# Short-convolution output stage: how the residual is rejoined, and how the block sums of the next weights are built

A Trainium2 kernel in Tile, reviewed for correctness before it was run.

## The reference

~~~python
import math
import jax, jax.numpy as jnp
from jax import lax
import numpy as np
D_MODEL = 1024
BATCH = 1
SEQ = 512
DEPTH = 2
DEC_BATCH = 1
DEC_SEQ = 256
PAST_LEN = 128
N_MIXERS = 2
N_ATTN_LAYERS = (DEPTH + 1) // 2
N_CONV_LAYERS = DEPTH // 2
HEAD_DIM = 64
N_HEADS = D_MODEL // HEAD_DIM
N_KV_HEADS = N_HEADS // 4
Q_PER_KV = N_HEADS // N_KV_HEADS
WINDOW = 128
BLOCK = 128
N_BUCKETS = 32
MAX_DISTANCE = 128
CONV_WIDTH = 3
D_FF = 4 * D_MODEL
PLE_DIM = 256
EPS = 1e-6
NEG_INF = -1e30
kernel_name = "hybrid_swa_shortconv_encoder"
def rms_norm(x, g):
    xf = x.astype(jnp.float32)
    y = xf * lax.rsqrt(jnp.mean(xf * xf, axis=-1, keepdims=True) + EPS)
    return (y * g.astype(jnp.float32)).astype(x.dtype)
def t5_bucket(rel):
    half = N_BUCKETS // 2
    max_exact = half // 2
    ret = jnp.where(rel > 0, half, 0)
    n = jnp.abs(rel)
    nf = jnp.maximum(n, 1).astype(jnp.float32)
    large = max_exact + (jnp.log(nf / max_exact) / math.log(MAX_DISTANCE / max_exact)
                         * (half - max_exact)).astype(jnp.int32)
    large = jnp.minimum(large, half - 1)
    return ret + jnp.where(n < max_exact, n, large)
def band_geometry(rel_bias):
    rel = (jnp.arange(3 * BLOCK)[None, :] - BLOCK) - jnp.arange(BLOCK)[:, None]
    in_window = jnp.abs(rel) <= WINDOW
    bias = rel_bias[t5_bucket(rel)].astype(jnp.float32)
    bias = jnp.transpose(bias, (2, 0, 1)).reshape(N_KV_HEADS, Q_PER_KV, BLOCK, 3 * BLOCK)
    return bias, in_window
def window_attention(h, w_qkv, w_o, sink, band_bias, in_window):
    b, s, _ = h.shape
    nb = s // BLOCK
    qkv = h @ w_qkv
    nq = N_HEADS * HEAD_DIM
    nk = N_KV_HEADS * HEAD_DIM
    q = qkv[..., :nq].reshape(b, nb, BLOCK, N_KV_HEADS, Q_PER_KV, HEAD_DIM)
    k = qkv[..., nq:nq + nk].reshape(b, s, N_KV_HEADS, HEAD_DIM)
    v = qkv[..., nq + nk:].reshape(b, s, N_KV_HEADS, HEAD_DIM)
    pad = ((0, 0), (BLOCK, BLOCK), (0, 0), (0, 0))
    kp = jnp.pad(k, pad)
    vp = jnp.pad(v, pad)
    sink_logit = sink.astype(jnp.float32).reshape(1, N_KV_HEADS, Q_PER_KV, 1, 1)
    scale = HEAD_DIM ** -0.5
    def block_fn(n):
        qb = lax.dynamic_index_in_dim(q, n, axis=1, keepdims=False)
        kb = lax.dynamic_slice_in_dim(kp, n * BLOCK, 3 * BLOCK, axis=1)
        vb = lax.dynamic_slice_in_dim(vp, n * BLOCK, 3 * BLOCK, axis=1)
        key_pos = n * BLOCK - BLOCK + jnp.arange(3 * BLOCK)
        valid = in_window & ((key_pos >= 0) & (key_pos < s))[None, :]
        logits = jnp.einsum('bqgrd,bkgd->bgrqk', qb, kb,
                            preferred_element_type=jnp.float32) * scale + band_bias
        logits = jnp.where(valid, logits, NEG_INF)
        m = jnp.maximum(jnp.max(logits, axis=-1, keepdims=True), sink_logit)
        pexp = jnp.exp(logits - m)
        denom = jnp.sum(pexp, axis=-1, keepdims=True) + jnp.exp(sink_logit - m)
        probs = (pexp / denom).astype(vb.dtype)
        return jnp.einsum('bgrqk,bkgd->bqgrd', probs, vb)
    out = lax.map(block_fn, jnp.arange(nb))
    out = jnp.moveaxis(out, 0, 1).reshape(b, s, nq)
    return out @ w_o
def short_conv(h, w_in, conv_w, w_out):
    s = h.shape[1]
    b_gate, c_gate, u = jnp.split(h @ w_in, 3, axis=-1)
    z = c_gate * u
    half = CONV_WIDTH // 2
    zp = jnp.pad(z, ((0, 0), (half, half), (0, 0)))
    conv = zp[:, 0:s] * conv_w[0]
    for t in range(1, CONV_WIDTH):
        conv = conv + zp[:, t:t + s] * conv_w[t]
    return (b_gate * conv) @ w_out
def trunk(x, p, rel_bias, attn_w_qkv, attn_w_o, attn_sink, conv_w_in, conv_w, conv_w_out,
          mlp_w_up, mlp_w_down, ple_w_gate, ple_w_proj, norm_mix, norm_mlp, norm_ple, final_norm):
    band_bias, in_window = band_geometry(rel_bias)
    for i in range(DEPTH):
        j = i // N_MIXERS
        h = rms_norm(x, norm_mix[i])
        if i % N_MIXERS == 0:
            x = x + window_attention(h, attn_w_qkv[j], attn_w_o[j], attn_sink[j], band_bias, in_window)
        else:
            x = x + short_conv(h, conv_w_in[j], conv_w[j], conv_w_out[j])
        h = rms_norm(x, norm_mlp[i])
        x = x + jnp.square(jax.nn.relu(h @ mlp_w_up[i])) @ mlp_w_down[i]
        gate = jax.nn.sigmoid(rms_norm(x, norm_ple[i]) @ ple_w_gate[i])
        x = x + (p[i] @ ple_w_proj[i]) * gate
    return rms_norm(x, final_norm)
def setup_inputs(seed: int = 0) -> dict:
    key = jax.random.key(seed)
    ks = jax.random.split(key, 20)
    f32 = jnp.float32
    D = D_MODEL
    qkv_w = (N_HEADS + 2 * N_KV_HEADS) * HEAD_DIM
    def nrm(k, shape, scale):
        return jax.random.normal(k, shape, f32) * scale
    return {
        "x_prompt": nrm(ks[0], (BATCH, SEQ, D), 1.0),
        "x_sample": nrm(ks[1], (DEC_BATCH, DEC_SEQ, D), 1.0),
        "p_prompt": nrm(ks[2], (DEPTH, BATCH, SEQ, PLE_DIM), 1.0),
        "p_sample": nrm(ks[3], (DEPTH, DEC_BATCH, DEC_SEQ, PLE_DIM), 1.0),
        "rel_bias": nrm(ks[4], (N_BUCKETS, N_HEADS), 0.3),
        "attn_w_qkv": nrm(ks[5], (N_ATTN_LAYERS, D, qkv_w), D ** -0.5),
        "attn_w_o": nrm(ks[6], (N_ATTN_LAYERS, N_HEADS * HEAD_DIM, D), (N_HEADS * HEAD_DIM) ** -0.5),
        "attn_sink": nrm(ks[7], (N_ATTN_LAYERS, N_HEADS), 0.5),
        "conv_w_in": nrm(ks[8], (N_CONV_LAYERS, D, 3 * D), D ** -0.5),
        "conv_w": nrm(ks[9], (N_CONV_LAYERS, CONV_WIDTH, D), CONV_WIDTH ** -0.5),
        "conv_w_out": nrm(ks[10], (N_CONV_LAYERS, D, D), D ** -0.5),
        "mlp_w_up": nrm(ks[11], (DEPTH, D, D_FF), D ** -0.5),
        "mlp_w_down": nrm(ks[12], (DEPTH, D_FF, D), D_FF ** -0.5),
        "ple_w_gate": nrm(ks[13], (DEPTH, D, D), D ** -0.5),
        "ple_w_proj": nrm(ks[14], (DEPTH, PLE_DIM, D), PLE_DIM ** -0.5),
        "norm_mix": 1.0 + nrm(ks[15], (DEPTH, D), 0.05),
        "norm_mlp": 1.0 + nrm(ks[16], (DEPTH, D), 0.05),
        "norm_ple": 1.0 + nrm(ks[17], (DEPTH, D), 0.05),
        "final_norm": 1.0 + nrm(ks[18], (D,), 0.05),
    }
def reference(x_prompt, x_sample, p_prompt, p_sample, rel_bias, attn_w_qkv, attn_w_o, attn_sink,
              conv_w_in, conv_w, conv_w_out, mlp_w_up, mlp_w_down, ple_w_gate, ple_w_proj,
              norm_mix, norm_mlp, norm_ple, final_norm):
    y_prompt = trunk(x_prompt, p_prompt, rel_bias, attn_w_qkv, attn_w_o, attn_sink, conv_w_in, conv_w,
                     conv_w_out, mlp_w_up, mlp_w_down, ple_w_gate, ple_w_proj,
                     norm_mix, norm_mlp, norm_ple, final_norm)
    y_sample = trunk(x_sample, p_sample, rel_bias, attn_w_qkv, attn_w_o, attn_sink, conv_w_in, conv_w,
                     conv_w_out, mlp_w_up, mlp_w_down, ple_w_gate, ple_w_proj,
                     norm_mix, norm_mlp, norm_ple, final_norm)
    return (y_prompt, y_sample)
_drawn_inputs = setup_inputs
def setup_inputs(seed=0):
    import zlib
    import numpy as np
    out = dict(_drawn_inputs(seed))
    spreads = {}
    factors = {'attn_sink': 54.835, 'norm_ple': 6.243}
    for name, (base, spread) in spreads.items():
        noise = np.random.default_rng([zlib.crc32(name.encode()), seed]).standard_normal(out[name].shape)
        drawn = base * np.exp(spread * noise) if base else spread * noise
        out[name] = __import__('jax').numpy.asarray(drawn.astype(out[name].dtype))
    for name, factor in factors.items():
        out[name] = (out[name] * factor).astype(out[name].dtype)
    return out
~~~

## The kernel before

This version passed the check below.

Parts that the change does not touch are left out, as marked.

~~~python
import heapq
import random
import sys
import types
from contextlib import ExitStack, contextmanager
import numpy as np
import concourse.bass as bass
import concourse.tile as tile
from concourse import mybir
from concourse._compat import with_exitstack
from concourse.masks import make_identity
F32 = mybir.dt.float32
F32R = mybir.dt.float32r
BF16 = mybir.dt.bfloat16
AF = mybir.ActivationFunctionType
ALU = mybir.AluOpType
PSUM = bass.MemoryType.PSUM
DRAM = bass.MemoryType.DRAM
ENGINES = [getattr(mybir.EngineType, e) for e in ("Activation", "PE", "DVE", "SP", "Pool")]
P = 128
D = 1024
KB = D // P
SEQS = (512, 256)
T = sum(SEQS)
HEADS, KV, HD = 16, 4, 64
REP = HEADS // KV
FF = 4096
EPS = 1e-6
NEG = -1e30
CH = 1024
BM, BS, BO, BT, BL = 1, 3, 1, 2, 5
NA = 2
WARM = 9
URGENT = 10.0
SOON = 30.0
LATER = 8.0
KEEP = 25.0
FG = 4
NG = FF // (FG * P)
H = T // 2
RESIDUAL = 100
SKEW = 512
ROWS = 32
EXP_LN = "natural_log_exp_and_others"
BACC = dict(dynamic_dma_scratch_size=512)
# ... lines 46 to 53 left out
class View:
# ... lines 55 to 84 left out
    def real(self):
        t = self.tile.tile()
# ... lines 87 to 109 left out
class Recorder:
    SEM, PIPE = 0.06, 2.6
    ROUNDS = 24
# ... lines 113 to 120 left out
    def begin(self, **behind):
        self.on, self.behind = True, behind
    def new(self, tag, bufs, make, shape, dt):
        ring = self.rings.setdefault(tag, [])
        t = Tile(make, shape, dt, (ring[-1] if ring else None, ring[-bufs] if len(ring) >= bufs else None))
        ring.append(t)
        if not self.on:
            self.names[t.tile().tensor.name] = t
# ... lines 129 to 186 left out
    def add(self, engine, what, run, outs, ins, line, table=None):
# ... lines 188 to 213 left out
        for ap in outs:
            self.touch(op, ap, True)
        if self.also is not None:
            op.pre[self.also] = True
        if table is not None:
            if self.tables[1] is not None:
# ... lines 220 to 232 left out
    def end(self):
        self.on, self.closed = False, True
        ops = self.ops
        for i, o in enumerate(ops):
# ... lines 237 to 359 left out
class Engine:
    def __init__(self, record, real, name):
        self.record, self.real, self.name = record, real, name
    def __getattr__(self, what):
# ... lines 364 to 367 left out
        def call(*args, **kw):
# ... lines 369 to 374 left out
            if self.name == "ACT":
# ... lines 376 to 380 left out
                elif names[0] == AF.Sigmoid:
                    table = "sigmoid"
            if self.name == "PE" and not kw.get("start", True):
                ins = [*ins, outs[0]]
            line = sys._getframe(1).f_lineno
# ... lines 386 to 388 left out
def trunk_kernel(ctx: ExitStack, tc: tile.TileContext, a: dict, out: bass.AP):
# ... lines 390 to 395 left out
    const = ctx.enter_context(tc.tile_pool(name="const", bufs=1))
    main = ctx.enter_context(tc.tile_pool(name="main", bufs=1))
    slots = ctx.enter_context(tc.tile_pool(name="slots", bufs=1))
    wp = ctx.enter_context(tc.tile_pool(name="wp", bufs=2))
    stat = ctx.enter_context(tc.tile_pool(name="stat", bufs=1))
    dram = ctx.enter_context(tc.tile_pool(name="dram", bufs=1, space=DRAM))
    tmp, turn, shift = None, 0, 0
    vec = const.tile([P, 7 * KB + 3 * KB], F32, name="vec")
# ... lines 404 to 407 left out
    sink = const.tile([P, HEADS], F32, name="sink")
    nsink = const.tile([P, HEADS], F32, name="nsink")
    ident = const.tile([P, P], F32, name="ident")
    make_identity(nc, ident[:])
    sparks = const.tile([P, P], BF16, name="sparks")
    dve.memset(sparks[:], 1.0)
    ones32 = const.tile([P, P], F32, name="ones32")
    dve.memset(ones32[:], 1.0)
    ones = const.tile([P, P], F32R, name="ones")
    dve.tensor_copy(ones[:], ones32[:])
    eps = const.tile([P, 1], F32, name="eps")
# ... lines 419 to 423 left out
    def home(source, n, dt, tag, name, bufs=1):
        def make():
            return source.tile([P, n], dt, tag=tag, name=name, bufs=bufs)
# ... lines 427 to 440 left out
    BANKS = {"A": 4, "C": 2, "B": 2}
    RINGS = {"A": ("S", "S", "S", "O"), "C": ("PT", "PT"), "B": ("mm0", "mm1")}
    PB = {"mm0": 1, "mm1": 1, "S": BS, "O": BO, "PT": BT}
# ... lines 444 to 456 left out
    def pieces(ps):
        return [(t, H * i, H * i + H) for i, t in enumerate(ps)]
    def group2(ps, terms, first=True, last=True):
        n = len(terms)
        for i, (wh, wl, xh, xl) in enumerate(terms):
# ... lines 462 to 486 left out
    def big(name, dt=F32):
        nonlocal turn
        if more is None:
            return tmp.tile([P, T], dt, tag="t", name=name)
# ... lines 491 to 499 left out
    class Norm:
# ... lines 501 to 514 left out
        def square(self, m, xb):
            if not self.begun:
                self.begun = True
                if self.aplace is None:
                    self.acc = home(stat, T, F32, "rstd", f"acc_{self.name}")[:]
# ... lines 520 to 526 left out
        def temp(self, name, dt=F32):
            if more is not None:
                return big(name, dt)[:, : self.n]
            return tmp.tile([P, T], dt, tag="n", name=name, bufs=3)[:, : self.n]
# ... lines 531 to 536 left out
        def table(self):
            if not self.ready:
                with record.issue_after(self.last):
                    act.preload_act_table_set(EXP_LN)
            self.ready = True
        def sum_squares(self, psum, also=None, parts=None, tag=None):
            n = self.n
# ... lines 544 to 549 left out
            if more is None:
                t = psum.tile([P, 1024], F32, tag="mm", name="ss")
# ... lines 552 to 587 left out
    class Norm7(Norm):
# ... lines 589 to 615 left out
        def combine(self, m):
            sums = Sums(None, None, [self.apart.pop(0) for _ in range(4)], self.xs, m)
            def copied(name, m):
                q = big("q")
                setattr(sums, name, q)
                act.activation(q[:], x(m), AF.Copy, scale=gain(self.i, m))
            return [
                lambda: copied("q1", m),
                lambda: copied("q2", m + KB // 2),
                *sums.steps(),
            ]
    class Sums:
# ... lines 628 to 676 left out
    def sum_places():
        return [home(more, CH, F32, f"sum{i}", "sum") for i in range(2)]
    def gathered(src1, src2):
        half, other = slice(0, 512), slice(512, CH)
        a, b = sum_places()
# ... lines 682 to 686 left out
    class Weights7:
        def __init__(self, src1, src2, sums=None):
            self.moved = sums is not None
            self.raw = [fetch(src1), fetch(src2)]
            self.w, self.parts, self.due, self.apart = {}, {}, set(), None
            self.s = sums or sum_places()
        def closing(self, place, others):
            c, t = slice(3 * P, 4 * P), slot(place, "closing")
# ... lines 695 to 719 left out
        def sums32(self):
# ... lines 721 to 724 left out
            dve.tensor_tensor(a[:, 512:], a[:, :512], r2[:, 512:], ALU.add)
        def sums14(self, part=None):
            if self.moved:
                return
            (r1, r2), (a, b) = self.raw, self.s
            if part != 1:
                dve.tensor_tensor(b[:, :512], r2[:, :512], r2[:, 512:], ALU.add)
            if part != 0:
                dve.tensor_tensor(b[:, 512:], r1[:, 512:], a[:, 512:], ALU.add)
        def high(self, group):
# ... lines 735 to 763 left out
        GROUPS = {
# ... lines 765 to 770 left out
    def product7(ps, w, key, xs, start, step=P, col=0):
# ... lines 772 to 775 left out
        for i, (a, b) in enumerate(terms):
            pe.matmul(ps, lhsT=a, rhs=b, start=start and i == 0, stop=i == len(terms) - 1, skip_group_check=True)
    def product_apart(ps, w, key, xs):
        if w.apart is None:
# ... lines 780 to 784 left out
        for i, (a, b) in enumerate(terms):
            pe.matmul(ps, lhsT=a, rhs=b, start=False, stop=i == len(terms) - 1, skip_group_check=True)
    pj = [dram.tile([KB, P, n], F32, name=f"pj{l}") for l, n in enumerate((T, SEQS[0]))]
    xp = dram.tile([KB, P, T], F32, name="xp")
    pjt = dram.tile([SEQS[1] // P, P, D // 2], F32, name="pjt")
# ... lines 790 to 794 left out
    class Plan:
        LATE = 6.0
        LANES = 8
        PASSES, GUARD, AHEAD, MIXED = 8, 1.0, 1.0, 1.2
        SEEDS, SPREAD, TRIALS = 1, 1.0, 8
        OWN = {"PE": 0.0, "ACT": 0.13, "DVE": 0.12, "POOL": 0.1, "SP": 0.0}
        OTHER = {"PE": 0.22, "ACT": 0.15, "DVE": 0.14, "POOL": 0.3, "SP": 0.1}
# ... lines 802 to 995 left out
    MM = {512: 0.2275, 384: 0.1743, 256: 0.12}
    psum = ctx.enter_context(tc.tile_pool(name="ps", bufs=1, space=PSUM))
    def mixer_attention():
        nonlocal tmp
        s1 = ExitStack()
        ap = s1.enter_context(tc.tile_pool(name="attn", bufs=2))
        tmp = s1.enter_context(tc.tile_pool(name="tmpA", bufs=3))
        odd = s1.enter_context(tc.tile_pool(name="odd", bufs=2))
        KHI, KLO, QS = (0, 1, 4, 8), (2, 3, 5, 9), (6, 7, 14, 15, 10, 11, 12, 13)
        W0 = SEQS[0]
        LW = 3 * P + 1
# ... lines 1007 to 1009 left out
        def bank(tag, name="mm"):
            return new(tag, PB[tag], lambda: psum.tile([P, 512], F32, tag=tag, name=name, bufs=PB[tag]))
        def temp(tag, name, dt=F32):
            return new(tag, 3, lambda: tmp.tile([P, T], dt, tag=tag, name=name, bufs=3))
# ... lines 1014 to 1026 left out
        def fetched(src):
            n = src.shape[1]
            raw = new("wraw", 3, lambda: wp.tile([P, CH], F32, name="wraw", bufs=3))
# ... lines 1030 to 1033 left out
        def pair_tiles():
            box = new("w", 2, None)
            box.make = lambda: [wp.tile([P, CH], F32R, name=n, bufs=2) for n in ("whi", "wlo")]
# ... lines 1037 to 1099 left out
        def pair(j, name, dt=F32):
            return new(f"x{j}", 1, lambda: main.tile([P, 2, T], dt, tag=f"x{j}", name=name))
        warm = bank("O", "warm")
        ET = mybir.EngineType
        copies = P // HEADS
        rbs = temp("n", "rbs", F32R)
        ohr = new("bias", 4, lambda: ap.tile([P, SKEW], F32R, tag="bias", name="ohr", bufs=4))
        oh = new("bias", 4, lambda: ap.tile([ROWS + 1, HEADS + SKEW], F32, tag="bias", name="oh", bufs=4))
        p0 = [temp("t", "p") for _ in range(2)]
        w0 = new("wraw", 3, lambda: wp.tile([P, CH], F32, name="wraw", bufs=3))
# ... lines 1110 to 1134 left out
        def dummy(n):
            def run():
                for _ in range(n):
                    pe.matmul(
                        warm.t[:].rearrange("p (a n) -> p a n", a=4), lhsT=sparks[:],
                        rhs=sparks[:, None, :].broadcast_to([P, 4, P]), start=True, stop=True,
                    )
            return run
# ... lines 1143 to 1217 left out
        stores = {}
        def projected(l, m, w, part, t, tags, vector):
            ops = []
            for ps, o, n, last in halves(w, part, tags, m % 4 * P, l == 0):
                def run(ps=ps, o=o, n=n):
                    dst, src = t.t[:, o : o + n], ps.t[:, :n]
# ... lines 1224 to 1230 left out
        HT = (("mm0", "mm1"), ("PT", "PT"), ("S", "S"))
        xs, acc, sqs = [], place(0, "acc", F32), []
        for m in range(KB):
            t = new("L", BL, lambda: odd.tile([P, 2 * LW], F32, tag="L", name="L", bufs=BL)[:, :T])
# ... lines 1235 to 1255 left out
        skew = dram.tile([P, ROWS // copies, SKEW], F32, name="skew")
# ... lines 1257 to 1278 left out
        r = new("rstd", 1, lambda: stat.tile([P, T], F32, tag="rstd", name="rstd_mix0"))
        rstd = first(r, "DVE", V(T), lambda: dve.scalar_tensor_tensor(
            r.t[:], v.t[:], 1.5, y.t[:], ALU.add, ALU.mult), [newton], [v.key, y.key])
        rc = new("rc", 1, lambda: odd.tile([P, T // P], F32, name="rc", bufs=1))
# ... lines 1283 to 1304 left out
        def keys(c, ps, tag):
            parts = scaled(ps, temp(tag, "kt"), False, tag)
            for j in range(2):
                g = 2 * c + j
                for kept, places, (part, ready) in ((khh, KHI, parts[0]), (kll, KLO, parts[1])):
                    dst = kept[g] = place(places[g], "kk")
                    dst.ready = []
                    for i in range(2):
                        def ends(dst=dst, part=part, i=i, j=j):
                            return (
                                dst.t[64 * i : 64 * i + 64, :].bitcast(F32),
                                part.t[64 * j : 64 * j + 64, :].bitcast(F32),
                            )
                        dst.ready.append(dma(dst, ends, 196608, [ready], [part.key] + ([dst.key] if i else []), rate=215e3))
        def queries(c, w, tags, tag):
            parts = scaled(halves(w, xs, tags), temp(tag, "qt"), True, tag)
            for j in range(2):
                h = 2 * c + j
                dst = qst[h] = place(QS[h % 8], "q")
                dst.ready = []
                for i, (part, ready) in enumerate(parts):
                    def ends(dst=dst, part=part, i=i, j=j):
                        return (
                            dst.t[64 * i : 64 * i + 64, :].bitcast(F32),
                            part.t[64 * j : 64 * j + 64, :].bitcast(F32),
                        )
                    dst.ready.append(dma(dst, ends, 196608, [ready], [part.key] + ([dst.key] if i else []), rate=215e3))
        wq = [prepared(fetched(a["w_q"][0]), KB)]
        skewed = dma(
# ... lines 1334 to 1352 left out
        vv = ap.tile([P, T // P, KV, 2, HD], F32R, name="vv", bufs=1)
# ... lines 1354 to 1380 left out
        def load_bias(g):
            biases[g] = []
            for hp in range(2):
                b = new("bias", 4, lambda: ap.tile([P, 2, 384], F32, name="bias", bufs=4))
# ... lines 1385 to 1396 left out
        def attend(g, n, lo_blk, hi_blk):
# ... lines 1398 to 1402 left out
            mn = new("mn", 2, lambda: odd.tile([P, REP], F32, name="mn"))
            sm = new("sm", 2, lambda: odd.tile([P, REP], F32, name="sm"))
            lg, sums = [], []
            for h in range(REP):
                hp, j = divmod(h, 2)
                H_ = REP * g + h
                if j == 0:
                    L = new("L", BL, lambda: odd.tile([P, 2 * LW], F32, tag="L", name="L", bufs=BL).rearrange(
# ... lines 1411 to 1414 left out
                L = lg[hp]
                S = bank("S", "S")
                def score(S=S, H_=H_):
                    q = qst[H_].t[:, n * P : (n + 1) * P]
                    kk = slice(k0 * P, k0 * P + w)
                    pe.matmul(S.t[:, :w], lhsT=q, rhs=khh_[g].t[:, kk], start=True, stop=False)
                    pe.matmul(S.t[:, :w], lhsT=q, rhs=kll_[g].t[:, kk], start=False, stop=True)
                s = first(S, "PE", 0.24 if nk == 2 else 0.35, score,
                          [qst[H_].ready, khh[g].ready, kll[g].ready], [qst[H_].key, khh[g].key, kll[g].key])
# ... lines 1424 to 1435 left out
                e = first(sm, *args, [mn.key, L.key]) if h == 0 else op(*args, [sm.key, mn.key, L.key])
                sums.append(e)
            rs = op("DVE", 0.09, lambda: dve.reciprocal(sm.t[:], sm.t[:]), [sums], [sm.key])
            normed = []
            for h in range(REP):
# ... lines 1441 to 1448 left out
            O = bank("O", "O")
            last = None
            for b in range(nk):
# ... lines 1452 to 1460 left out
                ph = new("ph", 2, lambda: ap.tile([P, 512], F32R, name="ph", bufs=2))
                pl = new("pl", 2, lambda: ap.tile([P, 512], F32R, name="pl", bufs=2))
                hi = first(ph, "ACT", A(512), lambda ph=ph, pt=pt: act.activation(ph.t[:], pt.t[:], AF.Copy), [t], [pt.key])
                lo = first(pl, "DVE", V(512), lambda ph=ph, pl=pl, pt=pt: dve.tensor_tensor(
                    pl.t[:], pt.t[:], ph.t[:].bitcast(F32), ALU.subtract), [hi], [pt.key, ph.key])
                def pv(b=b, part=None, i=0):
                    vb = vv[:, k0 + b, g, :, :].rearrange("p a d -> p (a d)")
                    pe.matmul(O.t[:], lhsT=vb, rhs=part.t[:], start=b == 0 and i == 0, stop=b == nk - 1 and i == 1)
                for i, (part, ready) in enumerate(((ph, hi), (pl, lo))):
                    run = lambda b=b, part=part, i=i, pv=pv: pv(b, part, i)
                    if last is None:
                        last = first(O, "PE", 0.2275, run, [ready, vready[k0 + b]], [part.key])
                    else:
                        last = op("PE", 0.2275, run, [ready, last, vready[k0 + b]], [O.key, part.key])
            ot = new("ot", 1, lambda: ap.tile([64, 512], F32, name="ot", bufs=1))
            o_ = first(ot, "ACT", A(512), lambda: act.activation(ot.t[:], O.t[64:128, :], AF.Copy), [last], [O.key])
# ... lines 1477 to 1576 left out
    more = ctx.enter_context(tc.tile_pool(name="more", bufs=1))
    tmp = ctx.enter_context(tc.tile_pool(name="tmpB", bufs=1))
# ... lines 1579 to 1589 left out
    PAIRED = [m + i for m in range(KB // 2) for i in (0, KB // 2)]
    def up_chunk(l, u):
        f = 4 * (u // 2) + u % 2
        return Weights7(a["up"][l, f], a["up"][l, f + 2])
    def run(steps, n=None):
        for _ in range(len(steps) if n is None else n):
# ... lines 1596 to 1601 left out
    def first_chunk(sources, norm, early, moved):
        w, sums = [], [None]
        def behind(i):
            if i == 3 and moved:
                sums[0] = gathered(*sources)
            if i == 6:
                w.append(Weights7(*sources, sums=sums[0]))
            if i == 7:
                begun(w[0])
# ... lines 1611 to 1613 left out
    ET = mybir.EngineType
    def second_inputs(norm, places):
        part = [], []
        ws, sums = [], []
        def behind(i):
            if i < 2:
                raw = fetch(a["p"][1, :, i, :])
                hi, lo = (slot(places[2 * i + p], "p1") for p in range(2))
                split(hi[:], lo[:], raw[:, :T])
                part[0].append(hi[:])
                part[1].append(lo[:])
            elif i == 3:
                ws.append(weight(a["proj"][1, 1], 2))
            elif i == 5:
                ws.append(Weights7(a["up"][0, 0], a["up"][0, 2], sums))
            if i == 2:
                sums.extend(gathered(a["up"][0, 0], a["up"][0, 2]))
            if i % 2 and i // 2 < KB // 2 - (norm.x12 is not None):
                run(norm.combine(i // 2))
        def product(m):
            ps = bank("AACCBB"[m], "pj")
            (hi, lo), s0 = ws[0], SEQS[0]
            for k in range(2):
                if m < KB // 2:
                    c, t = slice(m * P, m * P + P), slice(0, s0)
                    terms = [(w[:, c], x[:, t]) for w, x in ((hi[k], part[0][k]), (hi[k], part[1][k]), (lo[k], part[0][k]))]
                else:
                    t = slice(s0 + (m - KB // 2) * P, s0 + (m - KB // 2 + 1) * P)
                    terms = [(x[:, t], w) for w, x in ((hi[k], part[0][k]), (hi[k], part[1][k]), (lo[k], part[0][k]))]
                for j, (a_, b_) in enumerate(terms):
                    pe.matmul(ps[:], lhsT=a_, rhs=b_, start=k == 0 and j == 0, stop=k == 1 and j == 2)
# ... lines 1645 to 1659 left out
    def seven_parts(w, xs, make, then, opened, late, out, apart=False, closing=None):
# ... lines 1661 to 1665 left out
        v = make()
        more7 = isinstance(v, Weights7)
        a = bank("A", "a")[:, :H]
        product7(a, w, "w11", xs, True)
        if opened:
            opened()
# ... lines 1672 to 1677 left out
        b = bank("B", "b")[:, :H]
        product7(b, w, "s3", xs, True)
        p = big("p")[:, :H]
        act.activation(p, b, AF.Copy)
# ... lines 1682 to 1716 left out
    def mlp(l, norm, nxt, w, places, early, spare, product=None, follow=None, closing=None):
# ... lines 1718 to 1781 left out
        class Squares:
# ... lines 1783 to 1790 left out
            def y12(self, a):
                rectified(self.y1, a, H, T, ALU.max)
        def up(u, w, make, then):
            out = Squares()
            v = seven_parts(w, xs, make, then, None if u else rooted, late, out, closing=None if u else closing)
            pend.extend(acts_of(u, out.y1, out.y2, (out.y2, out.y1)))
            return v
        def down(g, h, w, make, then):
# ... lines 1799 to 1820 left out
            a = [bank("A", "a")[:, :H] for _ in range(2)]
            products(a, "w11", True)
            c = copies("C", a)
            lull()
            if v:
                v.sums32()
            b = [bank("B", "b")[:, :H] for _ in range(2)]
            products(b, "s3", True)
            p = big("p")
            for i in range(2):
# ... lines 1831 to 1884 left out
            return v
        ups = [(up, u) for u in range(2 * NG)]
        jobs = ups[:2]
        for g in range(NG - 1):
# ... lines 1889 to 1893 left out
        with record.as_written({ET.Activation, ET.PE, ET.DVE}):
            if product:
                ahead(norm, product, w, places[3:5] + places[6:7] + places[12:])
            for i, (job, *args) in enumerate(jobs):
                def make():
# ... lines 1899 to 1901 left out
                    if what is not down:
                        return up_chunk(l, *n)
                    k = (KB // 2) * n[0] + 2 * n[1]
                    return Weights7(a_down[k], a_down[k + 1])
                a_down = a["down"][l]
                w = job(*args, w, make, None)
# ... lines 1908 to 1946 left out
    def last_stage(norm, full, rest, prs, kept, accs):
# ... lines 1948 to 1950 left out
        NT = s1 // P
        BLOCK = slice(0, 4 * P), slice(4 * P, 6 * P), slice(6 * P, D)
# ... lines 1953 to 1977 left out
        def chunk(raw):
# ... lines 1979 to 1982 left out
            return w, [h, l]
        def product(ps, n, cost, terms, o=0, prev=None, begin=True, end=True):
            for i, (wt, xt) in enumerate(terms):
                def run(i=i, wt=wt, xt=xt):
# ... lines 1987 to 2006 left out
        def root(acc, keys, added, n, tag, sets, r):
            ah, al, v = temp("n", "ah", F32R), temp("n", "al", F32R), temp("n", "v")
            h = first(ah, "ACT", A(n), lambda: act.activation(ah.t[:, :n], acc(), AF.Copy), [added], keys)
            l = first(al, "DVE", V(n), lambda: dve.tensor_tensor(
                al.t[:, :n], acc(), ah.t[:, :n].bitcast(F32), ALU.subtract), [h], [ah.key, *keys])
            sums, vs = [], []
            for o, e in ((0, s0), (s0, T))[: 1 + (n > s0)]:
                b = ps(tag, "ss")
                def run(b=b, o=o, e=e):
                    for i, z in enumerate((ah, al)):
                        pe.matmul(b.t[:, : e - o], lhsT=ones[:], rhs=z.t[:, o:e], start=i == 0, stop=i == 1)
                sums.append((b, o, e, first(b, "PE", 2 * MM[e - o], run, [h, l], [ah.key, al.key])))
                sums[-1][3].bonus = SOON
                vs.append(either(o)(v, "DVE", V(e - o), lambda b=b, o=o, e=e: dve.tensor_scalar(
                    v.t[:, o:e], b.t[:, : e - o], 1.0 / D, EPS, ALU.mult, ALU.add), [sums[-1][3]], [b.key] + [v.key] * (o > 0)))
            ln, y = temp("n", "ln"), temp("n", "y")
            def logs():
                y.t = y.make()
                for b, o, e, _ in sums:
                    act.activation(ln.t[:, o:e], b.t[:, : e - o], AF.Ln, scale=1.0 / D, bias=eps[:])
                act.activation(y.t[:, :n], ln.t[:, :n], AF.Exp, scale=-0.5)
                act.activation(ln.t[:, :n], y.t[:, :n], AF.Square)
            y.op = e = first(ln, "ACT", 3 * A(n) + 0.3 + 1.28 * sets, logs, [y.free, *[z[3] for z in sums]],
                             [y.key, *[z[0].key for z in sums]])
            if y.ahead is not None:
                e.behind.append(y.ahead.op)
# ... lines 2033 to 2079 left out
        KO = (2, 3, 4, 5, 6, 7, 0, 1)
# ... lines 2081 to 2157 left out
        SS, ST = 4, 10
# ... lines 2159 to 2269 left out
                    hi, lo = t[:, :H], t[:, H:]
                    act.activation(hi, y[:, o : o + H], AF.Copy)
                    dve.tensor_tensor(lo, y[:, o : o + H], hi.bitcast(F32), ALU.subtract)
                    self.xs[k][self.m] = hi, lo
        def split2(self):
            hi, lo = (slot(i, "yh") for i in self.places["x2"])
            act.activation(hi[:], self.q2[:], AF.Copy)
            dve.tensor_tensor(lo[:], self.q2[:], hi[:].bitcast(F32), ALU.subtract)
            self.keep((hi, lo), ("x21", "x22"))
        def high(self, i):
            q = (self.q1, self.q2)[i]
            t = [slot(k, "t7") for k in self.places["t"][i]]
            act.activation(t[0][:], q[:], AF.Copy)
            self.keep(t, (("t1", "t3"), ("t4", "t2"))[i])
            self.t = self.t + [t] if i else [t]
    class Joined:
        def __init__(self, c):
            self.one, self.two, self.moved = x(c), x(c + KB // 2), c in BY_DMA
        def y22(self, a, p):
            t = self.two
            if self.moved:
                dve.scalar_tensor_tensor(t[:, H:], a, -1.0, p, ALU.mult, ALU.subtract)
                return
            b = t.split(2)
            dve.tensor_tensor(b, b, p[:, None, :].broadcast_to([P, 2, H]), ALU.subtract)
            dve.tensor_tensor(t[:, H:], t[:, H:], a, ALU.subtract)
        def y11(self, c):
            if self.moved:
                act.activation(self.one[:, :H], c, AF.Copy)
            else:
                dve.tensor_tensor(self.one[:, :H], self.one[:, :H], c, ALU.add)
        def y21(self, d, p):
            t = self.two[:, :H]
            if self.moved:
                dve.scalar_tensor_tensor(t, d, -1.0, p, ALU.mult, ALU.subtract)
            else:
                dve.tensor_tensor(t, t, d, ALU.subtract)
        def y12(self, a):
            if self.moved:
                act.activation(self.one[:, H:], a, AF.Copy)
            else:
                dve.tensor_tensor(self.one[:, H:], self.one[:, H:], a, ALU.add)
    GATHERED, BY_DMA = (1, ), (0, 1, 2, )
    def mixer_conv(norm, w, early, nxt, wide, held, yplaces, parts, closing=None, closing_out=None):
        xs = norm.xs
        s0, s1 = SEQS
        Z, n1 = T + 3, T + 1
        r = r2 = None
        pend = []
        zs, ts = ([slot(i, name, F32, T + P)[:, :Z] for i in ps] for name, ps in (("z", wide[:2]), ("y", wide[2:])))
        for z in zs:
            for o in (0, s0 + 1, T + 2):
                pool.memset(z[:, o : o + 1], 0.0)
        ys = {}
        yparts = {k: {} for k in (*QS7.values(), "x12")}
        def late(n=1):
            for _ in range(n):
                if pend:
                    pend.pop(0)()
        def columns(o, e):
            for f, g, k in ((0, s0, 1), (s0, T, 2)):
                f, g = max(o, f), min(e, g)
                if f < g:
                    yield f, g, slice(f + k, g + k)
        def into(kind, i, src, o, e):
            if kind == 2:
                b = bs[i]
                dve.tensor_tensor(b[:, o:e], src, r[:, o:e], ALU.mult)
                return
            for f, g, c in columns(o, e):
                z = zs[i][:, c]
                dve.tensor_tensor(z, (r2[:, f:g], z)[kind], src[:, f - o : g - o], ALU.mult)
        def taps():
            def first(i):
                act.activation(ts[i][:, :n1], zs[i][:, :n1], AF.Copy, scale=tap(0, m + i))
            def other(t, i):
                dve.scalar_tensor_tensor(
                    ts[i][:, :n1], zs[i][:, t : t + n1], tap(t, m + i), ts[i][:, :n1], ALU.mult, ALU.add
                )
            m = 2 * j
            return [
                lambda: (first(0), first(1)),
                *[lambda i=i: (other(1, i), other(2, i)) for i in range(2)],
            ]
        def results(j, bs, i):
            ys[2 * j + i] = slot(yplaces[2 * j + i], "ys", F32)
            for f, g, c in columns(0, T):
                dve.tensor_tensor(ys[2 * j + i][:, f:g], bs[i][:, f:g], ts[i][:, c.start - 1 : c.stop - 1], ALU.mult)
        class Out:
            def __init__(self, kind):
                self.kind = kind
            def y22(self, a, p):
                self.t = big("t")
                if self.kind == 2:
                    bs[:] = [big("b"), self.t]
                dve.tensor_tensor(self.t[:, H:], a, p, ALU.add)
            def y11(self, c):
                into(self.kind, 0, c, 0, H)
            def y21(self, d, p):
                t = self.t
                dve.tensor_tensor(t[:, :H], d, p, ALU.add)
                if self.kind == 2:
                    dve.scalar_tensor_tensor(t[:], t[:], -1.0, r[:], ALU.mult, ALU.mult)
                else:
                    into(self.kind, 1, t, 0, T)
            def y12(self, a):
                into(self.kind, 0, a, H, T)
        def rooted():
            nonlocal r, r2
            mixed = norm.x12 is not None
            for m in range(early, KB // 2 - mixed):
                run(norm.combine(m))
            parts = norm.acc_parts()
            norm.table()
            run(norm.rstd_steps(psum, norm.sum_squares(psum, parts=parts, tag="A")))
            r, r2 = norm.r, slot(held, "rstd2", F32)
            act.activation(r2[:], r, AF.Square)
            if mixed:
                run(norm.combine(KB // 2 - 1))
        FIRST = ["split1", "split2", "t13", ("high", 0), "t42", ("low", 0)]
        SECOND = [("high", 1), ("low", 1)]
        kept = {}
        def out_weights(c):
            f = a["w_out"][c], a["w_out"][c + KB // 2]
            return Weights7(*f, sums=gathered(*f) if c in GATHERED else None)
        with record.as_written({ET.Activation, ET.PE, ET.DVE}):
            for n in range(3 * KB // 2):
                j, kind = divmod(n, 3)
                bs = []
                last = n == 3 * KB // 2 - 1
                w = seven_parts(
                    w,
                    xs,
                    lambda: out_weights(0) if last else Weights7(*conv_sources(n + 1)),
                    None,
                    None if n else rooted,
                    late,
                    Out(kind),
                    apart=n > 0 and kind == 0,
                    closing=None if n else closing,
                )
                if kind == 1:
                    pend.extend(taps())
                elif kind == 2:
                    pend.extend(lambda j=j, bs=bs, i=i: results(j, bs, i) for i in (1, 0))
                    pend.append(lambda j=j: kept.update({j: Own(ys[2 * j], ys[2 * j + 1], parts[j], yparts, j)}))
                    steps = [FIRST + SECOND, FIRST, [], []][j]
                    pend.extend(lambda j=j, s=s: kept[j].step(s) for s in steps)
                if n == 3 * KB // 2 - 2:
                    pend.extend(lambda s=s: kept[1].step(s) for s in SECOND)
                    pend.extend(lambda s=s: kept[2].step(s) for s in FIRST + SECOND)
            late(len(pend))
            boxes.clear()
            for s in FIRST + SECOND:
                kept[3].step(s)
            for c in range(KB // 2):
                if c in (0, 2):
                    residual(c // 2, KB // 4 + c // 2)
                v = seven_parts(
                    w,
                    yparts,
                    lambda: out_weights(c + 1) if c + 1 < KB // 2 else up_chunk(1, 0),
                    None,
                    None if c + 1 < KB // 2 else lambda: [sp.dma_start(x(m), xp[m]) for m in (c, c + KB // 2)],
                    late,
                    Joined(c),
                    closing=None if c else closing_out,
                )
                w = v
                for m in (c, c + KB // 2):
                    if c in BY_DMA:
                        pool.dma_start(x(m), xp[m], accum_op=ALU.add)
                    nxt.block(m, x(m))
                if c + 1 < KB // 2:
                    run(nxt.combine(c))
        return w
    xs0 = [*range(32, 42), *range(8, 15), *range(7), *range(16, 20)]
    act0 = [7, *range(20, 24), 28, 29, *range(24, 28), 15, 30, 31]
    spare = [xs0[i] for i in (9, 16, 17, 20, 0, 3, 6, 18, 19, 21, 22, 23, 24, 25)]
    held0 = [xs0[i] for i in (1, 2, 4, 5, 7, 8, 10, 11, 26, 27)] + act0[:2] + xs0[12:16] + act0[2:3]
    n1 = Norm7(2, "mlp0", xs0[:12], act0[11], apart=xs0[12:], aside=act0[1])
    behind, product, w0 = second_inputs(n1, act0[7:11])
    w = [weight(a["w_o0"][2], 4)] * 2
    w2 = weight(a["w_o2"], 2, tag="z")
    for i, m in enumerate(PAIRED):
        if i == 1:
            w += [weight(a["w_o0"][3], 4)] * 2
        ps = both()
        if m < KB // 2:
            group2(ps, terms_of(w[m], [p[4:] for p in aos], col=m % 2 * P))
        else:
            group2(ps, terms_of(w2, [p[6:] for p in aos], col=(m - 4) * P))
        add(m, ps, xa[m])
        n1.block(m, x(m))
        behind(i)
    n2 = Norm(4, "ple0", held0[:16], held0[16])
    w = mlp(0, n1, n2, w0[1], act0, 3, spare, product, lambda: fetch(a["gate"][PAIRED[0]]), (act0[2], act0[5]))
    rest = act0[3:] + spare
    xs0, act0 = held0 + rest[:11], rest[11:]
    E = [RESIDUAL + m for m in range(KB)]
    own = xs0[17:] + act0[:9]
    xs2 = own[:10] + [E[0], E[4]] + own[10:18] + [E[1], E[5]] + own[18:] + [E[2], E[6], E[3], E[7]]
    wide = xs0[12:16]
    Y = xs0[:12] + act0[9:14]
# ... lines 2474 to 2486 left out
    n3 = Norm7(1, "mix1", xs2, act0[9], aside=xs0[10])
    w2, behind = first_chunk(conv_sources(0), n3, 2, True)
    ple(n2, n3, act0[10:13], behind, w)
    n4 = Norm7(3, "mlp1", xs1, None, aside=act1[1])
# ... lines 2491 to 2515 left out
def _layout(i):
# ... lines 2517 to 2534 left out
    return {
# ... lines 2536 to 2547 left out
        "w_out": cols(f["conv_w_out"][0].reshape(KB // 2, 2, P, D).transpose(1, 0, 2, 3).reshape(D, D)),
        "up": c(np.stack([cols(w) for w in f["mlp_w_up"]])),
        "down": c(np.stack([rows(w, FG, 256) for w in f["mlp_w_down"]])),
        "gate": cols(f["ple_w_gate"][0]),
# ... lines 2552 to 2555 left out
def kernel(**inputs):
# ... lines 2557 to 2560 left out
    for name, v in _layout(inputs).items():
        arrays[f"in_{name}"] = v
        args[name] = nc.dram_tensor(f"in_{name}", v.shape, mybir.dt.from_np(v.dtype), kind="ExternalInput").ap()
    out = nc.dram_tensor("out", (D * T,), F32, kind="ExternalOutput").ap()
# ... lines 2565 to 2570 left out
~~~

## The change

The change retunes the tail of `mixer_conv`. The first up-projection chunk of the second MLP now takes its block sums through `gathered`, as chunk 1 of the output weights already does, which takes those adds off the compute engines. Channel pair 2 leaves `BY_DMA`, so its residual is joined by DVE directly on `x(c)` and not by an accumulating Pool DMA after the fact. A `HALVED` option for half-gathered sums is wired in but left empty.

~~~diff
--- before.py
+++ after.py
@@ -2308,9 +2308,9 @@
             if self.moved:
                 act.activation(self.one[:, H:], a, AF.Copy)
             else:
                 dve.tensor_tensor(self.one[:, H:], self.one[:, H:], a, ALU.add)
-    GATHERED, BY_DMA = (1, ), (0, 1, 2, )
+    GATHERED, HALVED, BY_DMA = (1, 4, ), (), (0, 1, )
     def mixer_conv(norm, w, early, nxt, wide, held, yplaces, parts, closing=None, closing_out=None):
         xs = norm.xs
         s0, s1 = SEQS
         Z, n1 = T + 3, T + 1
@@ -2390,9 +2390,18 @@
         SECOND = [("high", 1), ("low", 1)]
         kept = {}
         def out_weights(c):
             f = a["w_out"][c], a["w_out"][c + KB // 2]
+            if c in HALVED:
+                return Weights7(*f, sums=half_gathered(*f), part=True)
             return Weights7(*f, sums=gathered(*f) if c in GATHERED else None)
+        def first_up():
+            if KB // 2 not in HALVED + GATHERED:
+                return up_chunk(1, 0)
+            f = a["up"][1, 0], a["up"][1, 2]
+            if KB // 2 in GATHERED:
+                return Weights7(*f, sums=gathered(*f))
+            return Weights7(*f, sums=half_gathered(*f), part=True)
         with record.as_written({ET.Activation, ET.PE, ET.DVE}):
             for n in range(3 * KB // 2):
                 j, kind = divmod(n, 3)
                 bs = []
@@ -2427,9 +2436,9 @@
                     residual(c // 2, KB // 4 + c // 2)
                 v = seven_parts(
                     w,
                     yparts,
-                    lambda: out_weights(c + 1) if c + 1 < KB // 2 else up_chunk(1, 0),
+                    lambda: out_weights(c + 1) if c + 1 < KB // 2 else first_up(),
                     None,
                     None if c + 1 < KB // 2 else lambda: [sp.dma_start(x(m), xp[m]) for m in (c, c + KB // 2)],
                     late,
                     Joined(c),
~~~

## The check

The check is the build for the chip, then a run in the instruction-level simulator with its race detector on. The run must end, and the outputs must be finite and agree with the reference within bounds. The ways it can end:

A. it passes
B. a data race: two accesses to the same memory (SBUF, PSUM or DRAM) that nothing orders, a PSUM bank conflict among them
C. a semaphore race: a wait that different increments can meet, or an increment or clear that is not ordered with a wait and can change what the wait sees
D. deadlock or hang: instructions wait on each other for ever, whether the build finds the cycle, the simulator stops, or the run times out
E. NaN or inf turns up in an output or on the way
F. wrong values: finite, but they differ from the reference by more than the check allows
G. a read of memory that was never written or still holds another tile's data, or an access out of bounds
H. the build refuses the kernel: no space, an operand or instruction that the hardware rules do not allow, or a check of the builder such as low-precision accumulation
I. the chip stops the program with an error

## The review, before the run

**Residual rows, c = 2 (least trust).** Two protocols fill `x(m)` in the output loop.

- When `moved` is true, `y11` and `y12` copy the product into `self.one`, and `y22` and `y21` write `self.two` without reading it. Then `pool.dma_start(x(m), xp[m], accum_op=ALU.add)` adds the saved residual.
- When `moved` is false, `Joined` works in place. `y22` starts with `b = t.split(2)` and `dve.tensor_tensor(b, b, ...)`, and `y11` reads `self.one[:, :H]`. The residual must already be in `x(c)` and `x(c + 4)`.

The only visible reload is `lambda: [sp.dma_start(x(m), xp[m]) for m in (c, c + KB // 2)]`. It is guarded by `None if c + 1 < KB // 2 else`, so it runs for c = 3 only and covers m = 3 and 7.

Coverage by trip, before the change:
- c = 0, 1, 2: accumulating DMA.
- c = 3: reload.

Coverage by trip, after the change:
- c = 0, 1: accumulating DMA.
- c = 2: no visible source.
- c = 3: reload.

The guard was the exact complement of the old `BY_DMA = (0, 1, 2, )` and was not changed with it.

Old contents cannot be relied on. `xs2` places operands in `E[0]` to `E[7]`, which are `RESIDUAL + m`, so the residual storage holds `mixer_conv` inputs. `boxes.clear()` ends that use. `residual(c // 2, KB // 4 + c // 2)` then appears to make new pair tiles: pairs 0 and 2 at c = 0, pairs 1 and 3 at c = 2. Pairs 1 and 3 would hold x(2), x(3), x(6) and x(7).

If `residual` only allocates, the first access to x(6) is the in-place subtract in `y22`. It reads bytes still owned by the earlier operand tile, and the simulator refuses that. x(2) has the same fault in `y11` and `y12`.

The body of `residual` is not shown. If it loads rows outside `BY_DMA`, the version is safe. An explicit reload for c = 3, whose rows lie in the same pairs as those of c = 2, argues against that. The existence of `BY_DMA` as a tunable tuple argues mildly for it.

**Gathered sums for the first up chunk.** `first_up` takes the branch `KB // 2 in GATHERED`. Its sources `a["up"][1, 0]` and `a["up"][1, 2]` equal `up_chunk(1, 0)`, since f = 0. `Weights7` would have called `sum_places()` anyway, so the tags `sum0` and `sum1` need no new space. The order of `gathered` before the two `fetch` calls matches `out_weights(1)`. A gathered chunk entering an MLP already occurs through `second_inputs`. Safe by analogy.

**Reuse of the sum slots.** The new sums are requested while chunk 3 is current, as chunk 1's are while chunk 0 is current. Neither current chunk is gathered, so the release pattern is the same. No new slot cycle is seen.

**Undefined names.** No definition of `half_gathered` is visible, and the shown `Weights7.__init__` has no `part` argument. With `HALVED = ()` neither branch runs. The concatenation `HALVED + GATHERED` is a valid tuple. Safe.

**Pool queue.** Two accumulating DMAs disappear at c = 2, and the new gather for the first up chunk is requested at the start of c = 3. Nothing visible depends on the removed DMAs except the residual itself.

**Numerics.** On valid data, in-place DVE adds and the accumulating DMA form the same sum up to rounding order. The signs agree: `y22` and `y21` subtract a, d and p in place, against `-a - p` and `-d - p` in the moved form.

**PSUM and semaphores.** Banks, accumulation groups and the written matmul order do not change. Tile derives the waits.

Chances: A 34, B 3, C 1, D 4, E 6, F 7, G 42, H 3, I 0.

Forecast: G.

## The result

The version read memory that it had not written, or went out of bounds.

~~~text
RuntimeError: Attempt to read data for sbuf tensor x_10974 (id: 1500) accessed memory that's potentially conflicting with
  - parts_10674 (line 426, id: 1451)
~~~

## The repair

A later version passed the same check. Against the failing version:

~~~diff
--- before.py
+++ after.py
@@ -2433,19 +2433,19 @@
                 kept[3].step(s)
             for c in range(KB // 2):
                 if c in (0, 2):
                     residual(c // 2, KB // 4 + c // 2)
                 v = seven_parts(
                     w,
                     yparts,
                     lambda: out_weights(c + 1) if c + 1 < KB // 2 else first_up(),
                     None,
-                    None if c + 1 < KB // 2 else lambda: [sp.dma_start(x(m), xp[m]) for m in (c, c + KB // 2)],
+                    None if c in BY_DMA else lambda: [sp.dma_start(x(m), xp[m]) for m in (c, c + KB // 2)],
                     late,
                     Joined(c),
                     closing=None if c else closing_out,
                 )
                 w = v
                 for m in (c, c + KB // 2):
                     if c in BY_DMA:
                         pool.dma_start(x(m), xp[m], accum_op=ALU.add)
                     nxt.block(m, x(m))
~~~

## Why

**The fault.** Each trip of the output loop needs the saved residual to reach `x(c)` and `x(c + 4)` by one of two routes. One is `pool.dma_start(x(m), xp[m], accum_op=ALU.add)`, run when `c in BY_DMA`. The other is a plain reload by `sp.dma_start(x(m), xp[m])`, after which `Joined` works in place.

The change cut `BY_DMA` from `(0, 1, 2, )` to `(0, 1, )`. The reload stayed under `None if c + 1 < KB // 2 else`, and with `KB = 8` that means c = 3 only. The old guard and the old tuple complemented each other; the new pair leaves a hole:
- c = 0, 1: accumulating DMA.
- c = 2: neither.
- c = 3: reload of m = 3 and 7.

**How the message comes about.** At c = 2, `residual(c // 2, KB // 4 + c // 2)` is called with (1, 3). Its body is not shown. The names fit new pair tiles holding x(2), x(3), x(6) and x(7).

`Joined(2)` now has `moved` false. Of the code shown, its first access to x(6) is in `y22`: `b = t.split(2)`, then `dve.tensor_tensor(b, b, ...)`, which reads as well as writes. x(2) meets the same in `y11`, which reads `self.one[:, :H]`. With no earlier write, the bytes still belong to an earlier tile.

The tool says this: the read of `x_10974` conflicts with `parts_10674`. It places the latter at line 426, which is `return source.tile([P, n], dt, tag=tag, name=name, bufs=bufs)` inside `home`. Slots numbered `RESIDUAL + m` (the list `E`) occur in `xs2`, so an operand tile made through `home` in residual storage fits.

**The repair.** It changes one line, to `None if c in BY_DMA else lambda: ...`. The reload now runs for c = 2 and c = 3, exactly the trips without an accumulating DMA. It is passed as `opened`, which `seven_parts` calls right after `product7(a, w, "w11", xs, True)`. The product `b` and the scratch `p`, by name and shape the argument that `y22` takes (its call is not shown), come later in that function. So the reload is written before the in-place access, and Tile orders the two.

This cures the fault. x(2) and x(6) now hold the residual that the in-place arithmetic needs. Keying the guard on `BY_DMA` also keeps the routes complementary for other values of the tuple, though no run of the new guard with another value is shown.

**What has nothing to do with it.** `HALVED = ()`, the branches that call `half_gathered`, `first_up`, and the 4 added to `GATHERED` are the same in the repaired version, which passed. Putting 2 back into `BY_DMA` would also close the hole (not run).

**Not settled.** The message does not say whether `x_10974` is the pair with x(2) or the one with x(6), nor which instruction made the read. The body of `residual` is inferred: had it loaded these rows, the read would not have been refused and the repair would not have been needed.

## On a chip

Yes, by the code: nothing would refuse the read, so the DVE adds and subtracts at c = 2 would work on leftover operand bytes in place of the residual, and x(2) and x(6) would go wrong without an error. This rests on the code alone; no chip run is shown.

## The review in hindsight

The review was right in letter and in cause. The deciding step was the table of coverage by trip, "c = 2: no visible source", together with the remark that the guard "was the exact complement of the old `BY_DMA = (0, 1, 2, )` and was not changed with it".

It then asked what the bytes would hold. From `xs2` placing operands in `E[0]` to `E[7]` it concluded that an earlier tile would still own them, which separated G from wrong values. The tool's `parts_10674`, made in `home`, agrees.

Its one open point was whether `residual` loads rows. It weighed that with the right evidence: the explicit reload for c = 3, whose rows appear to share pairs with those of c = 2, would be redundant if `residual` loaded them.

## What to carry to other kernels

When a change edits a tuple that selects between two routes for the same data, list every place that decides the route, and check trip by trip that exactly one of them fills each buffer. A guard written as an index comparison, such as `c + 1 < KB // 2`, may be a hidden copy of the tuple's old value. An in-place operation is a read: if it is the first access to a tile in recycled storage, the simulator refuses it.
